# A change to a kernel

A Trainium2 kernel in raw Bass. Each change is traced through the code before it is run; then its result is given, and at the end why.

## The inputs

From the reference program:

~~~python
D_MODEL = 1024
BATCH = 1
SEQ = 256
DEPTH = 1
NSA_WIDTH = D_MODEL // 2
POOL_WIDTH = D_MODEL // 4
SGU_WIDTH = D_MODEL // 4
MIX_WIDTH = NSA_WIDTH + POOL_WIDTH + SGU_WIDTH
NSA_HEADS = 8
NSA_KV_GROUPS = 2
HEADS_PER_GROUP = NSA_HEADS // NSA_KV_GROUPS
HEAD_DIM = NSA_WIDTH // NSA_HEADS
KV_WIDTH = NSA_KV_GROUPS * HEAD_DIM
GATE_WIDTH = NSA_HEADS * 3
CMP_STRIDE = 16
CMP_LEN = 2 * CMP_STRIDE
CMP_HIDDEN = 2 * HEAD_DIM
SEL_BLOCK = 64
SEL_TOPK = 16
N_LOCAL_SEL = 2
SEL_RATIO = SEL_BLOCK // CMP_STRIDE
SEL_AGG = (1.0, 2.0, 2.0, 2.0, 1.0)
FORCE_SCORE = 1e9
WINDOW = 512
Q_BLOCK = 128
REL_BUCKETS = 32
REL_MAX_DIST = 1024
POOL_WINDOWS = (2, 4, 8, 16)
POOL_GROUPS = len(POOL_WINDOWS)
POOL_CH = POOL_WIDTH // POOL_GROUPS
SGU_GROUPS = 4
SGU_CH = SGU_WIDTH // SGU_GROUPS
SGU_CHUNK = 128
IN_WIDTHS = (NSA_WIDTH, KV_WIDTH, KV_WIDTH, KV_WIDTH, KV_WIDTH, KV_WIDTH, KV_WIDTH,
             GATE_WIDTH, POOL_WIDTH, SGU_WIDTH, SGU_WIDTH)
MEM_LEN = 256
def setup_inputs(seed=0):
    out = dict(first_inputs(seed))
    for name, value in second_inputs(seed + 1).items():
        if name != "x":
            out[name + "_2"] = value
    return out
def setup_inputs(seed=0):
    import zlib
    import numpy as np
    out = dict(_drawn_inputs(seed))
    spreads = {}
    factors = {'cmp_b1': 8.0,
     'cmp_b2': 8.0,
     'sgu_norm_b': 8.0,
     'conv_b': 6.794,
     'norm_mix_2': 5.807,
     'gdn_norm_2': 8.0,
     'dsa_q_norm_2': 8.0,
     'dsa_k_norm_2': 8.0,
     'conv_dw_b_2': 8.0,
     'conv_ln_g_2': 64.0,
     'conv_ln_b_2': 43.938,
     'norm_mem_2': 8.0,
     'norm_cross_2': 8.0,
     'xa_q_norm_2': 8.0,
     'xa_k_norm_2': 8.0,
     'norm_mlp_2': 15.185}
    for name, (base, spread) in spreads.items():
        noise = np.random.default_rng([zlib.crc32(name.encode()), seed]).standard_normal(out[name].shape)
        drawn = base * np.exp(spread * noise) if base else spread * noise
        out[name] = __import__('jax').numpy.asarray(drawn.astype(out[name].dtype))
    for name, factor in factors.items():
        out[name] = (out[name] * factor).astype(out[name].dtype)
    return out
~~~

## The kernel

This version passes the check below. Parts that the changes do not touch are left out, as marked.

~~~python
from contextlib import ExitStack
import numpy as np
# ... lines 3 to 8 stand in the diff
P = 128
SEQ = 256
TT = SEQ // P
D = 1024
KD = D // P
EPS = 1e-6
MASKED = -1e30
HEADS = 8
# ... lines 17 to 21 left out
NCMP = SEQ // CMP_STRIDE - 1
CMP_PAIRS = CMP_LEN // 2
MEM_HEADS = 4
FFN = ((11 * D // 4) // 128) * 128
FFN_PAIRS = FFN // P
# ... lines 27 to 31 left out
CHUNK = 64
# ... lines 33 to 38 left out
MLP_UNITS = 4 * D // 256
# ... lines 40 to 48 left out
def columns(spec):
    at, out = 0, {}
    for name, width in spec:
        out[name] = (at, at + width)
        at += width
    return out, at
PAR, NPAR = columns([
    ("gains", 8 * KD), ("cmp_pos", 2 * CMP_PAIRS), ("cmp_b1", 2), ("cmp_w2", 128), ("cmp_b2k", 1),
    ("cmp_b2v", 128), ("relb", HEADS), ("pool_w", 128), ("pool_scale", 2), ("sgu_g", 256), ("sgu_b", 256),
    ("sgu_wT", 512), ("sgu_bias", 256),
    ("conv_w", FFN_PAIRS * 6), ("conv_b", FFN_PAIRS * 2), ("gdn_conv", 48), ("a_log", 1), ("dt_bias", 1),
# ... lines 60 to 67 left out
GAIN = {n: i for i, n in enumerate(["mix", "memkv", "mem", "ffn", "mix2", "mem2", "cross", "mlp"])}
def shape_constants():
    c = np.zeros((P, NCON), np.float32)
    def put(name, a):
        lo, hi = CON[name]
        c[:a.shape[0], lo:hi] = a.reshape(a.shape[0], hi - lo)
# ... lines 74 to 88 left out
    for g, w in enumerate(POOL_WINDOWS):
# ... lines 90 to 98 left out
    return h
RING = 5
# ... lines 101 to 106 stand in the diff
STATS = [(n, t) for n in ("mix", "memkv", "out_post", "mem", "wo_post", "ffn", "down_post", "mix2", "mem2", "cross", "mlp") for t in range(TT)] + [
    ("sgu", t) for t in range(TT)]
NSTAT = len(STATS)
def plan():
    tiles = [("bias_row",), ("bias_cmp",)]
    def norm(stage):
        tiles.extend(("normT", stage, t, half) for t in range(TT) for half in range(2))
# ... lines 114 to 128 left out
    norm("ffn")
    tiles.extend(("up", j) for j in range(FFN_PAIRS))
# ... lines 131 to 144 left out
    tiles.extend((n, t) for n in ("kA", "vA", "kk", "qk") for t in range(TT))
# ... lines 146 to 163 left out
    norm("mlp")
    tiles.extend(("m1", j) for j in range(MLP_UNITS))
    units = ["q0", "q1", "kcvc", "ksvs", "kwvw", "gates", "pool", "u", "v", "cmp_w1k", "cmp_w1v"]
    for product in ("mk", "mv", "out", "mq", "wo"):
        units += [(product, c) for c in range(4)]
    for j in range(FFN_PAIRS + DOWN_LAG):
        if j < FFN_PAIRS:
            units.append(("up", j))
        if j >= DOWN_LAG and j % 2 == 1:
            units.append(("down", (j - DOWN_LAG) // 2))
    units += ["cq", "ck", "ab", "ug0", "ug1"] + [("qkv", i) for i in range(6)] + [("z", 0), ("z", 1)]
    units += [("xk", 0), ("xk", 1), ("xv", 0), ("xv", 1)] + [("out2", i) for i in range(4)]
    units += [("xq", 0), ("xq", 1), ("xwo", 0), ("xwo", 1)]
    for j in range(MLP_UNITS + MLP_LAG):
        if j < MLP_UNITS:
            units.append(("m1", j))
        if j >= MLP_LAG:
            units.append(("m2", j - MLP_LAG))
    fills = []
    for product in ("mv", "o", "out", "wo", "down", "xv", "out2", "xwo", "m2"):
        fills += [(product, i) for i in range(2 if product in ("o", "xv") else 4)]
    return tiles, units, fills
def block_kernel(nc, a, out):
    ctx = ExitStack()
    with ctx:
        def sb(name, shape):
            return ctx.enter_context(nc.sbuf_tensor(name, shape, F32))
        def sem(name):
            return ctx.enter_context(nc.semaphore(name))
        ring = sb("weight_ring", [P, RING, 2048])
        x = sb("x_res", [P, TT, D])
        xn = sb("x_normed", [P, TT, D])
        hT = sb("hT", [P, KD, SEQ])
        mixT = sb("mixT", [P, KD, SEQ])
        par = sb("par", [P, NPAR])
        con = sb("con", [P, NCON])
# ... lines 200 to 206 stand in the diff
        def parc(name):
            return par[:, PAR[name][0]:PAR[name][1]]
        def conc(name):
            return con[:, CON[name][0]:CON[name][1]]
        def cut(at, *shape):
            n = int(np.prod(shape))
            assert at + n <= ARENA
            v = arena[:, at:at + n]
            if len(shape) == 1:
# ... lines 216 to 221 stand in the diff
        ident = conc("ident")
        gains = parc("gains").rearrange("p (s k) -> p s k", k=KD)
        tiles, units, fills = plan()
        TILE = {n: i for i, n in enumerate(tiles)}
        UNIT = {n: i for i, n in enumerate(units)}
        FILL = {n: i for i, n in enumerate(fills)}
        tile_full = sem("tile_full")
        tile_read = [sem(f"tile_read{b}") for b in range(NB)]
        acc_full = sem("acc_full")
        acc_read = sem("acc_read")
        unit_loaded = [sem(f"unit_loaded{s}") for s in range(RING)]
        unit_spent = sem("unit_spent")
# ... lines 234 to 237 left out
        def drained(name):
            return tile_read[TILE[name] % NB], TILE[name] // NB + 1
        def reader(name):
            return tile_read[TILE[name] % NB]
        def acc(name):
            return accs[FILL[name] % 4]
        def acc_filled(name):
            return acc_full, FILL[name] + 1
        def acc_drained(name):
            return acc_read, FILL[name] + 1
        def weights(name, *shape):
            v = ring[:, UNIT[name] % RING, :]
# ... lines 250 to 255 stand in the diff
        consts_in = sem("consts_in")
        x_in = [sem(f"x_in{t}") for t in range(TT)]
# ... lines 258 to 280 left out
        gated = sem("ffn_gated")
# ... lines 282 to 314 left out
        conv_mix = sem("conv_mix_ready")
        o_mix = sem("gdn_mix_ready")
# ... lines 317 to 322 stand in the diff
        pairs = cut(3072, 2, GROUPS, SEQ)
        blocks = cut(4096, 2, CMP_PAIRS, GROUPS, NCMP)
# ... lines 325 to 342 left out
        kmT = cut(16384, KD, SEQ)
        vm = cut(18432, TT, D)
# ... lines 345 to 349 left out
        pool_d = cut(19552, 2, SEQ)
        qmT = cut(0, KD, SEQ)
# ... lines 352 to 360 stand in the diff
        dqT = cut(1024, 2, SEQ)
        dqiT = cut(1536, 2, SEQ)
# ... lines 363 to 396 left out
        xqT = cut(4096, XA_HEADS, SEQ)
        xq_sq = cut(5120, XA_HEADS, SEQ)
# ... lines 399 to 406 stand in the diff
            chunk2[f"xk{i}"] = (xkT[:, 2 * i:2 * i + 2, :], mixT[:, 2 * i:2 * i + 2, :], 1.0 / P, EPS, "xk_norm")
        for i in range(4):
# ... lines 409 to 414 left out
        ACROSS = {n: i for i, n in enumerate(chunk2)}
        STATI = {n: i for i, n in enumerate(STATS)}
# ... lines 417 to 419 left out
        hT_free = {"mix": None, "memkv": full(("v",)), "mem": acc_filled(("mv", 3)), "ffn": full(("mq", 3))}
        hT_free.update({"mix2": full(("up", FFN_PAIRS - 1)), "mem2": full(("z", 1)), "cross": acc_filled(("xv", 1)),
                        "mlp": full(("xq", 1))})
        LAST_OF_UNIT = {u: full((u,)) for u in ("q0", "q1", "kcvc", "ksvs", "kwvw", "gates", "pool", "u", "v")}
        LAST_OF_UNIT.update({"cmp_w1k": full(("cmp_h",)), "cmp_w1v": full(("cmp_h",))})
        LAST_OF_UNIT.update({u: full(u) for u in units if u in TILE})
        LAST_OF_UNIT.update({u: full((u,)) for u in ("cq", "ck", "ug0", "ug1")})
        LAST_OF_UNIT["ab"] = full(("widx",))
        spent = 0
        last_unit = {}
        for u in units:
            if isinstance(u, tuple) and u not in TILE:
                last_unit[u[0]] = u
        SPENT = {}
        for u in units:
            if u in LAST_OF_UNIT:
                continue
            product = u[0]
            if last_unit[product] == u:
                LAST_OF_UNIT[u] = acc_filled((product, 1 if product == "xv" else 3))
            else:
                spent += 1
                SPENT[u] = spent
                LAST_OF_UNIT[u] = (unit_spent, spent)
# ... lines 444 to 451 left out
        def source(u):
            at = {"q0": 0, "q1": 256, "kcvc": 512, "ksvs": 768, "kwvw": 1024, "gates": 1280, "pool": 1304,
                  "u": 1560, "v": 1816}
            if u in at:
                n = 24 if u == "gates" else 256
                return (KD, n), cols(w_in, at[u], n)
# ... lines 458 to 460 left out
            if u in at2:
                lo, n = at2[u]
                return (KD, n), cols(w_in2, lo, n)
            kind, i = u
            wide = {"mk": "w_mk", "mq": "w_mq"}
            tall = {"mv": "w_mv", "out": "w_out", "wo": "w_mo", "down": "w_down"}
            if kind in wide:
                return (KD, 256), cols(a[wide[kind]].rearrange("(k p) c -> p k c", p=P), 256 * i, 256)
            if kind in tall:
                return (2, D), rows(a[tall[kind]], i)
            if kind == "up":
                return (KD, 256), cols(w_up, 256 * i, 256)
            if kind == "qkv":
                return (KD, 256), cols(w_in2, 256 * i, 256)
            if kind == "z":
                return (KD, 256), cols(w_in2, 1536 + 256 * i, 256)
            if kind == "xk":
                return (KD, 256), cols(xa_wkv, 256 * i, 256)
            if kind == "xv":
                return (4, 512), xa_wkv[:, 4 * i:4 * i + 4, 512:1024]
            if kind == "xq":
                return (KD, 256), cols(a["xa_wq"].rearrange("(k p) c -> p k c", p=P), 256 * i, 256)
            if kind == "m1":
                return (KD, 256), cols(a["mlp_w1"].rearrange("(k p) c -> p k c", p=P), 256 * i, 256)
            return (2, D), rows(a[{"out2": "w_out2", "xwo": "xa_wo", "m2": "mlp_w2"}[kind]], i)
        block = ctx.enter_context(nc.Block())
        @block.sync
        def _(sp):
# ... lines 489 to 495 stand in the diff
            sp.dma_start(x[:, 1, :], a["x"][P:2 * P, :]).then_inc(x_in[1], 16)
            for u in units:
                load(u)
            for t in range(TT):
                sp.wait_ge(*acc_drained(("m2", 2 * t + 1)))
                sp.dma_start(out[P * t:P * t + P, :], x[:, t, :]).then_inc(out_done, 16)
            sp.wait_ge(out_done, 16 * TT)
        @block.gpsimd
        def _(pool):
            chain = [0]
            def link(ins):
                chain[0] += 1
                ins.then_inc(pool_chain, 1)
                pool.wait_ge(pool_chain, chain[0])
# ... lines 510 to 512 left out
            def rstd(name, halves, n=D):
# ... lines 514 to 518 left out
            def load_post_gain(n):
# ... lines 520 to 522 left out
                pool.dma_start(post_gain[:, :], bass.AP(tensor=g.tensor, offset=g.offset, ap=[[0, P], [1, D]])).then_inc(gain_in, 16)
# ... lines 524 to 540 left out
            for g, w in enumerate(POOL_WINDOWS):
                dst = spare[g]
                link(pool.tensor_tensor(dst[:, :, 16:272], src[:, :, 16:272], src[:, :, 16 - w // 2:272 - w // 2], ALU.add))
                half = slice(64 * (g % 2), 64 * (g % 2) + 64)
                link(pool.tensor_copy(pool_s[half, g // 2, :], dst[half, g // 2, 16:272]))
                src = dst
            link(pool.tensor_tensor(pool_s, pool_s, conc("inv_count").rearrange("p (c t) -> p c t", c=2), ALU.mult))
            pool.tensor_tensor(pool_d, pool_s, pool_a[:, :, 16:272], ALU.subtract).then_inc(pooled, 1)
# ... lines 549 to 554 left out
            for name in STATS:
                if name[0] in ("mem2", "cross", "mlp"):
# ... lines 557 to 559 left out
                if name in (("mem", 1), ("ffn", 1)):
# ... lines 561 to 565 left out
            for t in range(TT):
                pool.wait_ge(picked, t + 1)
                link(pool.tensor_scalar(dmask[t], idx_score[t], -3.2e38, 1.0, ALU.is_le, ALU.subtract))
# ... lines 569 to 580 left out
            for stage in ("cross", "mlp"):
                for t in range(TT):
                    rstd((stage, t), False)
        @block.scalar
        def _(act):
            chain = [0]
            def link(ins):
                chain[0] += 1
                ins.then_inc(act_chain, 1)
                act.wait_ge(act_chain, chain[0])
            def square(name, views):
                if STATI[name]:
                    act.wait_ge(squares, STATI[name])
                for j, v in enumerate(views):
                    ins = act.activation(junk[:, 0:v.shape[-1]], v, ACT.Square, accum_out=stat(name, j))
# ... lines 596 to 598 left out
            def drain(name, dst, src, func=ACT.Copy, **kw):
# ... lines 600 to 610 left out
            act.wait_ge(*full(("normT", "mix", 1, 1)))
# ... lines 612 to 617 left out
            for j, u in enumerate(("ksvs", "kwvw")):
                name = (u,)
                drain(name, keysT[:, j, :], bank(name)[:, 0:SEQ])
                act.activation(values[:, j, :, :], bank(name)[:, SEQ:512].rearrange("p (t d) -> p t d", t=TT),
                               ACT.Copy).then_inc(reader(name), 1)
# ... lines 623 to 652 left out
            for t in range(TT):
                for half in range(2):
                    f = ("mv", 2 * t + half)
                    act.wait_ge(*acc_filled(f))
                    act.activation(vm[:, t, 512 * half:512 * half + 512], acc(f)[:, :], ACT.Copy).then_inc(acc_read, 1)
            for i in range(2):
                f = ("o", i)
                act.wait_ge(*acc_filled(f))
                act.activation(mixT[:, 2 * i:2 * i + 2, :], acc(f)[:, :].rearrange("p (c t) -> p c t", c=2),
                               ACT.Copy).then_inc(acc_read, 1)
            def post_squares(product, stage):
                for t in range(TT):
                    act.wait_ge(*acc_filled((product, 2 * t + 1)))
                    square((stage, t), [acc((product, 2 * t + half))[:, :] for half in range(2)])
            def next_squares(stage, n_updates):
                for t in range(TT):
                    act.wait_ge(x_done, n_updates + t + 1)
                    square((stage, t), [x[:, t, :]])
# ... lines 671 to 675 left out
            for t in range(TT):
                for hp in range(2):
# ... lines 678 to 681 left out
                        ins = act.activation(mprobs[t][:, h, :], bank(("ms", t, hp))[:, SEQ * j:SEQ * j + SEQ], ACT.Exp,
                                             bias=msoft[:, t, 0, h:h + 1], accum_out=msoft[:, t, 1, h:h + 1])
# ... lines 684 to 691 stand in the diff
                name = ("up", j)
                act.wait_ge(*full(name))
                if j >= 3:
                    act.wait_ge(gated, j - 2)
                for g in range(2):
                    ins = act.activation(conv[j % 3][:, g, :], bank(name)[:, SEQ * g:SEQ * g + SEQ], ACT.Identity,
                                         scale=cw[:, j, g, 2:3], bias=cb[:, j, g:g + 1])
                ins.then_inc(tap2, 1)
            def gate_gelu(j):
                act.wait_ge(*drained(("up", j)))
                if j >= 2:
                    act.wait_ge(gated, j - 1)
# ... lines 704 to 710 stand in the diff
            next_squares("mix2", 4)
            def across_squares(tag):
                raw, sq = chunk2[tag][:2]
                act.activation(sq, raw, ACT.Square).then_inc(across_sq, 1)
# ... lines 715 to 722 left out
            act.activation(kidxT, bank(("ck",))[:, SEQ:512], ACT.Copy).then_inc(reader(("ck",)), 1)
# ... lines 724 to 731 left out
            act.activation(dv, bank(("dk",))[:, SEQ:SEQ + P].rearrange("p (t d) -> p t d", t=TT), ACT.Copy
# ... lines 733 to 737 left out
            def gdn_last_tap(i):
                name = ("qkv", i)
                act.wait_ge(*full(name))
                for c in range(2):
                    ins = act.activation(qkv[:, 2 * i + c, :], bank(name)[:, SEQ * c:SEQ * c + SEQ], ACT.Copy,
# ... lines 743 to 767 left out
            act.wait_ge(*full(("normT", "mix2", 1, 1)))
# ... lines 769 to 780 left out
            for t in range(TT):
                act.wait_ge(*acc_filled(("xv", t)))
                act.activation(xv[:, t, :], acc(("xv", t))[:, :], ACT.Copy).then_inc(acc_read, 1)
# ... lines 784 to 815 left out
            act.activation(conv_sq, conv_y, ACT.Square).then_inc(conv_sq_ready, 1)
# ... lines 817 to 833 left out
            def squares_of_sum(product, stage):
                for t in range(TT):
                    act.wait_ge(*acc_drained((product, 2 * t + 1)))
                    square((stage, t), [x[:, t, :]])
# ... lines 838 to 846 left out
            for t in range(TT):
                for hp in range(2):
# ... lines 849 to 852 left out
                        ins = act.activation(xprobs[t][:, h, :], bank(("xs", t, hp))[:, SEQ * j:SEQ * j + SEQ], ACT.Exp,
                                             bias=xsoft[:, t, 0, h:h + 1], accum_out=xsoft[:, t, 1, h:h + 1])
# ... lines 855 to 865 stand in the diff
            def link(ins):
                chain[0] += 1
                ins.then_inc(dve_chain, 1)
                dve.wait_ge(dve_chain, chain[0])
            def scale_rows(stage, src):
# ... lines 871 to 876 stand in the diff
                    dve.wait_ge(*free)
                for t in range(TT):
                    for half in range(2):
                        name = ("normT", stage, t, half)
                        dve.wait_ge(*full(name))
                        g = gains[:, GAIN[stage], 4 * half:4 * half + 4].unsqueeze(2).broadcast_to([P, 4, P])
# ... lines 883 to 888 stand in the diff
            dve.tensor_copy(cmp_bias, bank(("bias_cmp",))[:, 0:240].rearrange("p (t c h) -> p t h c", t=TT, c=NCMP)
                            ).then_inc(reader(("bias_cmp",)), 1)
# ... lines 891 to 907 left out
            for t in range(TT):
                dve.wait_ge(sgu_rstd, t + 1)
                link(dve.tensor_scalar(v_n[:, t, :], v_g[:, t, :], stat(("sgu", t)), stat(("sgu", t), 1),
                                       ALU.subtract, ALU.mult))
# ... lines 912 to 916 left out
            for j in range(4):
                rows_j = slice(32 * j, 32 * j + NCMP)
# ... lines 919 to 921 left out
            for t in range(TT):
# ... lines 923 to 925 left out
                for g in range(GROUPS):
                    name = ("cmp_s", t, g)
                    hs = slice(HG * g, HG * g + HG)
# ... lines 929 to 990 left out
            def post_norm(product, stage, n_gain):
                dve.wait_ge(gain_in, 16 * n_gain)
                for t in range(TT):
                    dve.wait_ge(rstd_ready, STATI[(stage, t)] + 1)
                    for half in range(2):
                        c = slice(512 * half, 512 * half + 512)
                        dve.scalar_tensor_tensor(out=xn[:, t, c], in0=acc((product, 2 * t + half))[:, :],
                                                 scalar=stat((stage, t)), in1=post_gain[:, c], op0=ALU.mult,
# ... lines 999 to 1018 left out
            for t in range(TT):
                for hp in range(2):
                    name = ("mpT", t, hp)
                    dve.wait_ge(*full(name))
# ... lines 1023 to 1028 stand in the diff
            cw = parc("conv_w").rearrange("p (j g w) -> p j g w", g=2, w=3)
            def taps(j):
                name = ("up", j)
                dve.wait_ge(tap2, j + 1)
                for s in (1, 2):
                    for g in range(2):
                        c = conv[j % 3][:, g, s:SEQ]
# ... lines 1036 to 1038 left out
                        link(ins)
                ins.then_inc(reader(name), 1)
            def gate_times_value(j):
# ... lines 1042 to 1051 stand in the diff
            scale_rows("mix2", lambda t: x[:, t, :])
            drain_norm("mix2")
            link(dve.memset(y_pad[:, :, 0:CONV_TAPS - 1], 0.0))
# ... lines 1055 to 1096 left out
            def topk_round(t, last):
# ... lines 1098 to 1100 left out
                if last:
# ... lines 1102 to 1111 left out
            while taps_left:
# ... lines 1113 to 1121 left out
            dve.tensor_tensor(by_chunk(last_less), by_chunk(dec)[:, :, CHUNK - 1:CHUNK].broadcast_to([4, NCHUNK, CHUNK]),
                              by_chunk(dec), ALU.subtract).then_inc(decay_sum, 1)
# ... lines 1124 to 1234 left out
            while taps31[0] < CONV_TAPS:
# ... lines 1236 to 1245 left out
            for n in range(NCHUNK):
                t, r = n // 2, slice(CHUNK * (n % 2), CHUNK * (n % 2) + CHUNK)
# ... lines 1248 to 1256 left out
                if n < NCHUNK - 1:
# ... lines 1258 to 1261 left out
                    else:
                        for h in range(GDN_HEADS):
                            at = CHUNK * n + CHUNK - 1
                            ins = dve.scalar_tensor_tensor(out=state[:, h, :], in0=state[:, h, :],
                                                           scalar=exp_decay[:, h, at:at + 1], in1=heads(name)[:, h, :],
# ... lines 1267 to 1273 left out
            def add_product(product):
                for t in range(TT):
                    for half in range(2):
                        f = (product, 2 * t + half)
                        c = slice(512 * half, 512 * half + 512)
                        dve.wait_ge(*acc_filled(f))
                        dve.tensor_tensor(x[:, t, c], acc(f)[:, :], x[:, t, c], ALU.add).then_inc(acc_read, 1)
# ... lines 1281 to 1298 left out
            for t in range(TT):
                for hp in range(2):
                    name = ("xpT", t, hp)
# ... lines 1302 to 1315 stand in the diff
            def open_tile(name):
                i = TILE[name]
                if i >= NB:
                    pe.wait_ge(tile_read[i % NB], i // NB)
                return banks[i % NB]
            def norm_T(stage, first):
                for t in range(TT):
                    pe.wait_ge(normed, first + t + 1)
                    for half in range(2):
                        ps = open_tile(("normT", stage, t, half))
                        for k in range(4):
                            c = P * (4 * half + k)
                            ins = pe.transpose(ps[:, P * k:P * k + P], xn[:, t, c:c + P], ident)
                        ins.then_inc(tile_full, 1)
            def wide(out, w, lo, n=P, src=None):
                for k in range(KD):
                    ins = pe.matmul(out, w[:, k, lo:lo + n], (hT if src is None else src)[:, k, :], start=(k == 0), stop=(k == KD - 1))
                return ins
            def tall(out, w, lo, n, t):
                for k in range(KD):
                    ins = pe.matmul(out, hT[:, k, P * t:P * t + P], w[:, k, lo:lo + n], start=(k == 0), stop=(k == KD - 1))
                return ins
            def pair_of_chunks(name, unit):
                ps = open_tile(name)
                pe.wait_ge(*loaded(unit))
# ... lines 1341 to 1346 stand in the diff
                for kk in range(nk):
                    for t in range(TT):
                        for half in range(2):
                            ins = pe.matmul(acc((product, 2 * t + half))[:, :], lhs(kk, t),
                                            w[:, kk, 512 * half:512 * half + 512], start=(first and kk == 0),
                                            stop=(last and kk == nk - 1))
                            if last and kk == nk - 1:
                                ins.then_inc(acc_full, 1)
                if not last:
                    ins.then_inc(unit_spent, 1)
# ... lines 1357 to 1359 left out
            def product(name, unit, src):
                open_product(name)
                for i in range(4):
                    product_unit(name, (unit, i), i == 0, i == 3, lambda kk, t: src[:, 2 * i + kk, P * t:P * t + P])
# ... lines 1364 to 1370 left out
            for t in range(TT):
                for c in range(NCMP):
                    lo = SEQ - 1 + P * t - (CMP_STRIDE * c + CMP_LEN - 1)
                    at = (t * NCMP + c) * HEADS
                    ins = pe.matmul(ps[:, at:at + HEADS], hots[0:REL_BUCKETS + 1, lo:lo + P], relb, start=True, stop=True)
            ins.then_inc(tile_full, 1)
            norm_T("mix", 0)
            for stage_tile in (("normT", "mix", t, half) for t in range(TT) for half in range(2)):
                pe.wait_ge(*drained(stage_tile))
            pair_of_chunks(("q0",), "q0")
            pair_of_chunks(("q1",), "q1")
            pair_of_chunks(("kcvc",), "kcvc")
            for u in ("ksvs", "kwvw"):
                ps = open_tile((u,))
                pe.wait_ge(*loaded(u))
                w = weights(u, KD, 256)
# ... lines 1387 to 1391 left out
            pe.wait_ge(*loaded("gates"))
            for t in range(TT):
                ins = tall(ps[:, 24 * t:24 * t + 24], weights("gates", KD, 24), 0, 24, t)
            ins.then_inc(tile_full, 1)
            pair_of_chunks(("pool",), "pool")
            pair_of_chunks(("u",), "u")
            ps = open_tile(("v",))
            pe.wait_ge(*loaded("v"))
            for t in range(TT):
                ins = tall(ps[:, SEQ * t:SEQ * t + SEQ], weights("v", KD, 256), 0, 256, t)
# ... lines 1402 to 1404 left out
            for kv, u in enumerate(("cmp_w1k", "cmp_w1v")):
                pe.wait_ge(*loaded(u))
                w = weights(u, CMP_PAIRS, P)
# ... lines 1408 to 1423 left out
            def head_rows(h):
                return slice(DK * (h // HG), DK * (h // HG) + DK)
# ... lines 1426 to 1451 left out
            for h in range(4):
                for t in range(TT):
                    at = SEQ * (h // 2) + P * t
# ... lines 1455 to 1458 left out
            for t in range(TT):
                for half in range(2):
                    pe.wait_ge(*drained(("normT", "memkv", t, half)))
            for c in range(4):
                pair_of_chunks(("mk", c), ("mk", c))
            product("mv", "mv", hT)
# ... lines 1465 to 1471 left out
            def probs_T(h):
                for t in range(TT):
                    pe.wait_ge(weighed, 1 + t * (HEADS + 1) + h + 1)
                    ps = open_tile(("pT", t, h))
                    for j in range(2):
                        for s in range(t + 1):
                            at = P * (j * (t + 1) + s)
                            ins = pe.transpose(ps[:, at:at + P], probs[t][h][:, j, P * s:P * s + P], ident)
                    ins.then_inc(tile_full, 1)
            def attend(h):
# ... lines 1482 to 1490 left out
                o = acc(f)[DK * (h % 2):DK * (h % 2) + DK, SEQ * (c % 2):SEQ * (c % 2) + SEQ]
# ... lines 1492 to 1495 left out
                r = slice(32 * (h % HG), 32 * (h % HG) + NCMP)
                return pe.matmul(o, cmp_v[r, DK * g:DK * g + DK], cmp_pT[r, g, :], start=False, stop=True)
            for h in range(HEADS + 1):
                if h < HEADS:
                    probs_T(h)
                if h >= 1:
                    attend(h - 1).then_inc(acc_full if (h - 1) % 4 == 3 else heads_done, 1)
# ... lines 1503 to 1508 left out
            for t in range(TT):
                for half in range(2):
                    pe.wait_ge(*drained(("normT", "mem", t, half)))
            for c in range(4):
                pair_of_chunks(("mq", c), ("mq", c))
# ... lines 1514 to 1525 left out
            for t in range(TT):
                for hp in range(2):
                    pe.wait_ge(weighed, TT * (HEADS + 1) + 2 * t + hp + 1)
                    ps = open_tile(("mpT", t, hp))
                    for j in range(2):
                        for s in range(TT):
                            at = P * (2 * j + s)
                            ins = pe.transpose(ps[:, at:at + P], mprobs[t][:, 2 * hp + j, P * s:P * s + P], ident)
# ... lines 1534 to 1543 left out
                                        mprobsT[:, c, s, :], start=(s == 0), stop=(s == TT - 1))
                ins.then_inc(tile_full, 1)
            for c in range(4):
# ... lines 1547 to 1564 stand in the diff
                        pe.wait_ge(*drained(("normT", stage, t, half)))
            def across_sum(tag):
                pe.wait_ge(across_sq, ACROSS[tag] + 1)
# ... lines 1568 to 1576 left out
            drained_norm("mix2")
            pair_of_chunks(("cq",), "cq")
            ps = open_tile(("ck",))
            pe.wait_ge(*loaded("ck"))
            w = weights("ck", KD, 192)
# ... lines 1582 to 1585 left out
            pe.wait_ge(*loaded("ab"))
            w = weights("ab", KD, 12)
# ... lines 1588 to 1593 left out
            pair_of_chunks(("ug0",), "ug0")
            pair_of_chunks(("ug1",), "ug1")
# ... lines 1596 to 1614 left out
            pair_of_chunks(("qkv", 0), ("qkv", 0))
            across_sum("dq")
            across_sum("dk")
            for t in range(TT):
                for par in range(2):
# ... lines 1620 to 1622 left out
                    r = slice(DK * par, DK * par + DK)
# ... lines 1624 to 1627 left out
            for i in range(1, 6):
                pair_of_chunks(("qkv", i), ("qkv", i))
            for i in range(2):
                pair_of_chunks(("z", i), ("z", i))
            norm_T("mem2", 10)
            drained_norm("mem2")
            for i in range(2):
                pair_of_chunks(("xk", i), ("xk", i))
            pe.wait_ge(acc_read, FILL[("xv", 0)])
            for i in range(2):
                pe.wait_ge(*loaded(("xv", i)))
                w = weights(("xv", i), 4, 512)
                for kk in range(4):
                    for t in range(TT):
                        ins = pe.matmul(acc(("xv", t))[:, :], hT[:, 4 * i + kk, P * t:P * t + P], w[:, kk, :],
                                        start=(i == 0 and kk == 0), stop=(i == 1 and kk == 3))
                        if i == 1 and kk == 3:
                            ins.then_inc(acc_full, 1)
                if i == 0:
                    ins.then_inc(unit_spent, 1)
# ... lines 1648 to 1659 left out
            for t in range(TT):
                pe.wait_ge(d_weighed, t + 1)
                for par in range(2):
                    ps = open_tile(("dpT", t, par))
                    for j in range(2):
                        for s in range(t + 1):
                            at = P * (j * (t + 1) + s)
# ... lines 1667 to 1682 left out
            for t in range(TT):
                for kind in range(4):
                    at = 16 * t + 4 * kind
# ... lines 1686 to 1749 left out
            for n in range(NCHUNK):
                t, lo = n // 2, CHUNK * (n % 2)
                r = slice(lo, lo + CHUNK)
# ... lines 1753 to 1780 left out
            drained_norm("cross")
            for i in range(2):
                pair_of_chunks(("xq", i), ("xq", i))
# ... lines 1784 to 1794 left out
            for t in range(TT):
                for hp in range(2):
                    pe.wait_ge(x_weighed, 2 * t + hp + 1)
                    ps = open_tile(("xpT", t, hp))
                    for j in range(2):
                        for s in range(TT):
                            at = P * (2 * j + s)
                            ins = pe.transpose(ps[:, at:at + P], xprobs[t][:, 2 * hp + j, P * s:P * s + P], ident)
# ... lines 1803 to 1815 left out
                pe.wait_ge(*drained(("xo", c)))
            open_product("xwo")
# ... lines 1818 to 1833 stand in the diff
        lo, hi = spec[name]
        v = np.asarray(v)
        c[:v.shape[0], lo:hi] = v.reshape(v.shape[0], hi - lo)
# ... lines 1837 to 1842 left out
def small_parameters(i):
# ... lines 1844 to 1846 left out
    both["gains"] = np.stack([by_partition(a(n), KD) for n in (
# ... lines 1848 to 1862 left out
    both["conv_w"] = a("conv_w")[0].reshape(3, 2, FFN_PAIRS, P).transpose(3, 2, 1, 0)
    both["conv_b"] = a("conv_b")[0].reshape(2, FFN_PAIRS, P).transpose(2, 1, 0)
# ... lines 1865 to 1880 left out
def kernel(**inputs):
# ... lines 1882 to 1885 left out
    q = w_in[:, :512].reshape(D, GROUPS, HG, DK).transpose(0, 2, 1, 3).reshape(D, 512)
    w_up = i["w_up"][0].reshape(D, 2, FFN_PAIRS, P).transpose(0, 2, 1, 3).reshape(D, 2 * FFN)
# ... lines 1888 to 1900 left out
    for n, v in arrays.items():
        v = np.ascontiguousarray(v)
        feed[f"in_{n}"] = v
        args[n] = nc.dram_tensor(f"in_{n}", v.shape, mybir.dt.from_np(v.dtype), kind="ExternalInput").ap()
    out = nc.dram_tensor("out_x", (SEQ, D), F32, kind="ExternalOutput").ap()
    block_kernel(nc, args, out)
    r = run_bass_kernel_spmd(nc, [feed], core_ids=[0])
    return r.results[0]["out_x"].reshape(1, SEQ, D)
~~~

## The check

Each version is built for the chip and then run in the instruction-level simulator with its race detector on. The run must end, and the outputs must be finite and agree with the reference within bounds. A version can fail by a data race, a semaphore race, a deadlock, NaN or inf, wrong values, a read of memory that it has not written, or a refusal by the build. The simulator fills memory that was never written with NaN and refuses most reads of bytes that still belong to an earlier tile.

## Change 1, to the kernel above

~~~diff
--- before.py
+++ after.py
@@ -3,6 +3,7 @@
 import concourse.bass as bass
 from concourse import mybir
 F32 = mybir.dt.float32
+F32R = mybir.dt.float32r
 ALU = mybir.AluOpType
 ACT = mybir.ActivationFunctionType
 AX = mybir.AxisListType.X
@@ -101,6 +102,9 @@
 DOWN_LAG = 2
 NB = 4
 ARENA = 24576
+SPLIT_PRODUCTS = ("up", "down", "m1", "m2")
+SPLIT_STAGES = ("ffn", "mlp")
+SPLIT_RING = 3
 TOPK_ROUNDS = DSA_TOPK // 8
 MLP_LAG = 2
 MEM_DIM = D // MEM_HEADS
@@ -200,7 +204,11 @@
         post_gain = sb("post_gain", [P, D])
         junk = sb("act_junk", [P, D])
         stats = sb("stats", [P, 2 * NSTAT])
-        arena = sb("arena", [P, ARENA])
+        with nc.sbuf_tensor("arena", [P, ARENA], F32) as arena:
+            pass
+        SPLIT_AT = 4096
+        sb("arena_below_split", [P, SPLIT_AT])
+        split = ctx.enter_context(nc.sbuf_tensor("split_operands", [P, ARENA - SPLIT_AT], F32R))
         banks = [ctx.enter_context(nc.psum_tensor(f"work{b}", [P, 512], F32)) for b in range(NB)]
         accs = [ctx.enter_context(nc.psum_tensor(f"acc{b}", [P, 512], F32)) for b in range(4)]
         bias_rows_dram = nc.dram_tensor("bias_rows_scratch", [HEADS, DIST_COLS], F32, kind="Internal").ap()
@@ -216,6 +224,12 @@
                 return v
             names = "abcd"[:len(shape)]
             return v.rearrange(f"p ({' '.join(names)}) -> p {' '.join(names)}", **dict(zip(names, shape)))
+        def cut_split(at, *shape):
+            n = int(np.prod(shape))
+            assert at >= SPLIT_AT and at + n <= ARENA
+            names = "abcd"[:len(shape)]
+            return split[:, at - SPLIT_AT:at - SPLIT_AT + n].rearrange(
+                f"p ({' '.join(names)}) -> p {' '.join(names)}", **dict(zip(names, shape)))
         def eps_col(v):
             k = CON["eps"][0] + EPS_VALUES.index(v)
             return con[:, k:k + 1]
@@ -250,6 +264,18 @@
             n = int(np.prod(shape))
             names = "abcd"[:len(shape)]
             return v[:, 0:n].rearrange(f"p ({' '.join(names)}) -> p {' '.join(names)}", **dict(zip(names, shape)))
+        split_units = [u for u in units if u[0] in SPLIT_PRODUCTS]
+        SPLIT = {u: i for i, u in enumerate(split_units)}
+        high_ready = sem("weights_high_ready")
+        low_ready = sem("weights_low_ready")
+        h_high = sem("h_high_ready")
+        h_low = sem("h_low_ready")
+        def split_before(name):
+            return SPLIT[name] - 1 if name in SPLIT else -1
+        def split_weights(name, *shape):
+            names = "abcd"[:len(shape)]
+            return split_ring[SPLIT[name] % SPLIT_RING].rearrange(
+                f"p s ({' '.join(names)}) -> p s {' '.join(names)}", **dict(zip(names, shape)))
         def loaded(name):
             return unit_loaded[UNIT[name] % RING], 16 * (UNIT[name] // RING + 1)
         params_in = sem("params_in")
@@ -317,6 +343,7 @@
         x_max = sem("cross_neg_max")
         x_weighed = sem("cross_probs_weighed")
         relu_sq = sem("mlp_squared")
+        relu_high = sem("mlp_square_high")
         mix_tail = sem("mix_tail_ready")
         qT = cut(0, 4, SEQ)
         toeplitz = cut(1024, HEADS, SEQ)
@@ -352,9 +379,12 @@
         mprobs = [cut(2048 + 1024 * t, MEM_HEADS, SEQ) for t in range(TT)]
         mprobsT = cut(4096, MEM_HEADS, TT, SEQ)
         msoft = cut(6144, TT, 3, MEM_HEADS)
-        conv = [cut(8192 + 512 * i, 2, SEQ) for i in range(3)]
-        act_g = [cut(9728 + 256 * i, SEQ) for i in range(2)]
-        prod = [cut(10240 + 256 * i, SEQ) for i in range(4)]
+        conv = [cut(0 + 512 * i, 2, SEQ) for i in range(3)]
+        act_g = [cut(1536 + 256 * i, SEQ) for i in range(2)]
+        prod = [cut(2048 + 256 * i, SEQ) for i in range(2)]
+        prod_s = [cut_split(4096 + 512 * i, 2, SEQ) for i in range(4)]
+        hT_s = cut_split(16384, 2, KD, SEQ)
+        split_ring = [cut_split(at, 2, 2048) for at in (12288, 20480, 8192)]
         cqT = cut(0, 2, SEQ)
         ckvT = cut(512, SEQ)
         kidxT = cut(768, SEQ)
@@ -399,8 +429,9 @@
         xsoft = cut(6144, TT, 2, XA_HEADS)
         xprobs = [cut(6656 + 1024 * t, XA_HEADS, SEQ) for t in range(TT)]
         xprobsT = cut(8704, XA_HEADS, TT, SEQ)
-        relu_h = [cut(10752 + 512 * i, 2, SEQ) for i in range(2)]
-        relu2 = [cut(11776 + 512 * i, 2, SEQ) for i in range(3)]
+        relu_h = [cut(0 + 512 * i, 2, SEQ) for i in range(2)]
+        relu2 = [cut(1024 + 512 * i, 2, SEQ) for i in range(2)]
+        relu2_s = [cut_split(4096 + 1024 * i, 2, 2, SEQ) for i in range(3)]
         chunk2 = {"dq": (dqT, dsq, 1.0, 64 * EPS, "dq_norm"),
                   "dk": (dkT, dsk, 1.0 / 64, EPS, "dk_norm")}
         for i in range(2):
@@ -489,7 +520,8 @@
             def load(u):
                 i = UNIT[u]
                 if i >= RING:
-                    sp.wait_ge(*LAST_OF_UNIT[units[i - RING]])
+                    held = units[i - RING]
+                    sp.wait_ge(*((low_ready, SPLIT[held] + 1) if held in SPLIT else LAST_OF_UNIT[held]))
                 shape, src = source(u)
                 sp.dma_start(weights(u, *shape), src).then_inc(unit_loaded[i % RING], 16)
             sp.dma_start(x[:, 0, :], a["x"][0:P, :]).then_inc(x_in[0], 16)
@@ -684,8 +716,26 @@
                     ins.then_inc(reader(("ms", t, hp)), 1)
             for c in range(4):
                 drain(("mo", c), mixT[:, 2 * c:2 * c + 2, :], halves(("mo", c))).then_inc(reader(("mo", c)), 1)
+            split_done = [0]
+            def high_parts(upto):
+                while split_done[0] < min(upto + 1, len(split_units)):
+                    i = split_done[0]
+                    u = split_units[i]
+                    act.wait_ge(*loaded(u))
+                    if i >= SPLIT_RING:
+                        act.wait_ge(*LAST_OF_UNIT[split_units[i - SPLIT_RING]])
+                    act.activation(split_ring[i % SPLIT_RING][:, 0, :], weights(u, 2048), ACT.Copy).then_inc(high_ready, 1)
+                    split_done[0] += 1
+            def high_rows(stage):
+                for t in range(TT):
+                    for half in range(2):
+                        act.wait_ge(*drained(("normT", stage, t, half)))
+                        act.activation(hT_s[:, 0, 4 * half:4 * half + 4, P * t:P * t + P],
+                                       hT[:, 4 * half:4 * half + 4, P * t:P * t + P], ACT.Copy).then_inc(h_high, 1)
+            high_parts(2)
             post_squares("wo", "wo_post")
             next_squares("ffn", 2)
+            high_rows("ffn")
             cw = parc("conv_w").rearrange("p (j g w) -> p j g w", g=2, w=3)
             cb = parc("conv_b").rearrange("p (j g) -> p j g", g=2)
             def last_tap(j):
@@ -704,7 +754,9 @@
                 act.activation(act_g[j % 2], conv[j % 3][:, 0, :], ACT.Gelu_apprx_tanh).then_inc(gate_act, 1)
             for j in range(FFN_PAIRS + 1):
                 if j < FFN_PAIRS:
+                    high_parts(SPLIT[("up", j)] + 2)
                     last_tap(j)
+                    high_parts(split_before(("up", j + 1)) + 2)
                 if j >= 1:
                     gate_gelu(j - 1)
             post_squares("down", "down_post")
@@ -855,11 +907,19 @@
                     ins.then_inc(reader(("xs", t, hp)), 1)
             for c in range(2):
                 drain(("xo", c), mixT[:, 2 * c:2 * c + 2, :], halves(("xo", c))).then_inc(reader(("xo", c)), 1)
+            high_parts(SPLIT[("m1", 0)] + 2)
             squares_of_sum("xwo", "mlp")
+            high_rows("mlp")
             for j in range(MLP_UNITS):
+                high_parts(SPLIT[("m1", j)] + 2)
                 if j >= 2:
                     act.wait_ge(relu_sq, j - 1)
                 drain(("m1", j), relu_h[j % 2], halves(("m1", j)), ACT.Relu).then_inc(reader(("m1", j)), 1)
+                act.wait_ge(*drained(("m1", j)))
+                if j >= 3:
+                    act.wait_ge(unit_spent, SPENT[("m2", j - 3)])
+                act.activation(relu2_s[j % 3][:, 0], relu_h[j % 2], ACT.Square).then_inc(relu_high, 1)
+                high_parts(split_before(("m1", j + 1)) + 2)
         @block.vector
         def _(dve):
             chain = [0]
@@ -871,6 +931,7 @@
                 for t in range(TT):
                     dve.wait_ge(rstd_ready, STATI[(stage, t)] + 1 - 0)
                     dve.tensor_scalar(xn[:, t, :], src(t), stat((stage, t)), None, ALU.mult).then_inc(normed, 1)
+            n_parts = [0]
             def drain_norm(stage):
                 free = hT_free[stage]
                 if free is not None:
@@ -883,6 +944,13 @@
                         dve.tensor_tensor(hT[:, 4 * half:4 * half + 4, P * t:P * t + P],
                                           bank(name)[:, :].rearrange("p (k t) -> p k t", k=4), g,
                                           ALU.mult).then_inc(reader(name), 1)
+                if stage in SPLIT_STAGES:
+                    for t in range(TT):
+                        for half in range(2):
+                            n_parts[0] += 1
+                            dve.wait_ge(h_high, n_parts[0])
+                            at = slice(4 * half, 4 * half + 4), slice(P * t, P * t + P)
+                            dve.tensor_tensor(hT_s[:, 1, *at], hT[:, *at], hT_s[:, 0, *at], ALU.subtract).then_inc(h_low, 1)
             dve.wait_ge(*full(("bias_row",)))
             dve.tensor_copy(bias_rows[0:HEADS, :], bank(("bias_row",))[0:HEADS, 0:384]).then_inc(reader(("bias_row",)), 1)
             dve.wait_ge(*full(("bias_cmp",)))
@@ -1023,6 +1091,15 @@
                     dve.tensor_copy(mprobsT[:, 2 * hp:2 * hp + 2, :, P * t:P * t + P],
                                     bank(name)[:, :].rearrange("p (h s t) -> p h s t", h=2, s=TT)
                                     ).then_inc(reader(name), 1)
+            split_done = [0]
+            def low_parts(upto):
+                while split_done[0] < min(upto + 1, len(split_units)):
+                    i = split_done[0]
+                    dve.wait_ge(high_ready, i + 1)
+                    dve.tensor_tensor(split_ring[i % SPLIT_RING][:, 1, :], weights(split_units[i], 2048),
+                                      split_ring[i % SPLIT_RING][:, 0, :], ALU.subtract).then_inc(low_ready, 1)
+                    split_done[0] += 1
+            low_parts(2)
             post_norm("wo", "wo_post", 2)
             scale_rows("ffn", lambda t: x[:, t, :])
             drain_norm("ffn")
@@ -1042,10 +1119,15 @@
                 dve.wait_ge(gate_act, j + 1)
                 if j >= 4:
                     dve.wait_ge(unit_spent, SPENT[("down", (j - 4) // 2)])
-                dve.tensor_tensor(prod[j % 4], act_g[j % 2], conv[j % 3][:, 1, :], ALU.mult).then_inc(gated, 1)
+                dve.tensor_tensor(prod_s[j % 4][:, 0, :], act_g[j % 2], conv[j % 3][:, 1, :], ALU.mult)
+                link(dve.tensor_tensor(prod[j % 2], act_g[j % 2], conv[j % 3][:, 1, :], ALU.mult))
+                dve.tensor_tensor(prod_s[j % 4][:, 1, :], prod[j % 2], prod_s[j % 4][:, 0, :], ALU.subtract
+                                  ).then_inc(gated, 1)
             for j in range(FFN_PAIRS + 1):
                 if j < FFN_PAIRS:
+                    low_parts(SPLIT[("up", j)] + 2)
                     taps(j)
+                    low_parts(split_before(("up", j + 1)) + 2)
                 if j >= 1:
                     gate_times_value(j - 1)
             post_norm("down", "down_post", 3)
@@ -1302,14 +1384,17 @@
                     dve.wait_ge(*full(name))
                     dve.tensor_copy(xprobsT[:, 2 * hp:2 * hp + 2, :, P * t:P * t + P],
                                     bank(name)[:, :].rearrange("p (h s t) -> p h s t", h=2, s=TT)).then_inc(reader(name), 1)
+            low_parts(SPLIT[("m1", 0)] + 2)
             add_product("xwo")
             scale_rows("mlp", lambda t: x[:, t, :])
             drain_norm("mlp")
             for j in range(MLP_UNITS):
+                low_parts(SPLIT[("m1", j)] + 2)
                 dve.wait_ge(*drained(("m1", j)))
-                if j >= 3:
-                    dve.wait_ge(unit_spent, SPENT[("m2", j - 3)])
-                dve.tensor_tensor(relu2[j % 3], relu_h[j % 2], relu_h[j % 2], ALU.mult).then_inc(relu_sq, 1)
+                link(dve.tensor_tensor(relu2[j % 2], relu_h[j % 2], relu_h[j % 2], ALU.mult))
+                dve.wait_ge(relu_high, j + 1)
+                dve.tensor_tensor(relu2_s[j % 3][:, 1], relu2[j % 2], relu2_s[j % 3][:, 0], ALU.subtract).then_inc(relu_sq, 1)
+                low_parts(split_before(("m1", j + 1)) + 2)
             add_product("m2")
         @block.tensor
         def _(pe):
@@ -1341,6 +1426,32 @@
                 w = weights(unit, KD, 256)
                 wide(ps[:, 0:SEQ], w, 0)
                 wide(ps[:, SEQ:512], w, P).then_inc(tile_full, 1)
+            def split_matmul(out, lhs, rhs, start, stop):
+                for n, (p, q) in enumerate(((0, 0), (0, 1), (1, 0))):
+                    ins = pe.matmul(out, lhs(p), rhs(q), start=(start and n == 0), stop=(stop and n == 2))
+                return ins
+            def split_pair(name):
+                ps = open_tile(name)
+                pe.wait_ge(low_ready, SPLIT[name] + 1)
+                w = split_weights(name, KD, 256)
+                for c in range(2):
+                    for k in range(KD):
+                        ins = split_matmul(ps[:, SEQ * c:SEQ * c + SEQ], lambda p: w[:, p, k, P * c:P * c + P],
+                                           lambda p: hT_s[:, p, k, :], k == 0, k == KD - 1)
+                ins.then_inc(tile_full, 1)
+            def split_product_unit(unit, first, last, lhs):
+                pe.wait_ge(low_ready, SPLIT[unit] + 1)
+                w = split_weights(unit, 2, D)
+                for kk in range(2):
+                    for t in range(TT):
+                        for half in range(2):
+                            ins = split_matmul(acc((unit[0], 2 * t + half))[:, :], lambda p: lhs(p, kk, t),
+                                               lambda p: w[:, p, kk, 512 * half:512 * half + 512], first and kk == 0,
+                                               last and kk == 1)
+                            if last and kk == 1:
+                                ins.then_inc(acc_full, 1)
+                if not last:
+                    ins.then_inc(unit_spent, 1)
             def product_unit(product, unit, first, last, lhs, nk=2):
                 pe.wait_ge(*loaded(unit))
                 w = weights(unit, nk, 2048 // nk)
@@ -1547,18 +1658,16 @@
                 pe.wait_ge(*drained(("mo", c)))
             product("wo", "wo", mixT)
             norm_T("ffn", 6)
-            for t in range(TT):
-                for half in range(2):
-                    pe.wait_ge(*drained(("normT", "ffn", t, half)))
+            pe.wait_ge(h_low, 4)
             open_product("down")
             for j in range(FFN_PAIRS + DOWN_LAG):
                 if j < FFN_PAIRS:
-                    pair_of_chunks(("up", j), ("up", j))
+                    split_pair(("up", j))
                 if j >= DOWN_LAG and j % 2 == 1:
                     i = (j - DOWN_LAG) // 2
                     pe.wait_ge(gated, 2 * i + 2)
-                    product_unit("down", ("down", i), i == 0, i == FFN_PAIRS // 2 - 1,
-                                 lambda kk, t: prod[(2 * i + kk) % 4][:, P * t:P * t + P])
+                    split_product_unit(("down", i), i == 0, i == FFN_PAIRS // 2 - 1,
+                                       lambda p, kk, t: prod_s[(2 * i + kk) % 4][:, p, P * t:P * t + P])
             def drained_norm(stage):
                 for t in range(TT):
                     for half in range(2):
@@ -1818,16 +1927,16 @@
             for i in range(2):
                 product_unit("xwo", ("xwo", i), i == 0, i == 1, lambda kk, t: mixT[:, 2 * i + kk, P * t:P * t + P])
             norm_T("mlp", 14)
-            drained_norm("mlp")
+            pe.wait_ge(h_low, 8)
             open_product("m2")
             for j in range(MLP_UNITS + MLP_LAG):
                 if j < MLP_UNITS:
-                    pair_of_chunks(("m1", j), ("m1", j))
+                    split_pair(("m1", j))
                 if j >= MLP_LAG:
                     i = j - MLP_LAG
                     pe.wait_ge(relu_sq, i + 1)
-                    product_unit("m2", ("m2", i), i == 0, i == MLP_UNITS - 1,
-                                 lambda kk, t: relu2[i % 3][:, kk, P * t:P * t + P])
+                    split_product_unit(("m2", i), i == 0, i == MLP_UNITS - 1,
+                                       lambda p, kk, t: relu2_s[i % 3][:, p, kk, P * t:P * t + P])
 def pack(n, spec, parts):
     c = np.zeros((P, n), np.float32)
     for name, v in parts.items():
~~~

### Trace

1. Hunks in order.
- Constants: `F32R`, `SPLIT_PRODUCTS`, `SPLIT_STAGES`, `SPLIT_RING = 3`.
- Arena: the handle is made and released, then `arena_below_split` (4096 columns) and `split_operands` (20480 columns, F32R) are allocated. `cut_split` is added.
- `split_units`, `SPLIT`, four semaphores, `split_before`, `split_weights`, and `relu_high`.
- Layout: `conv`, `act_g`, `prod` move to 0..2560; `prod_s` 4096..6144; `hT_s` 16384..20480; `split_ring` at 12288, 20480, 8192. `relu_h`, `relu2` move to 0..2048; `relu2_s` 4096..7168.
- SP: a slot held by a split unit is released by `low_ready`.
- ACT: `high_parts`, `high_rows`, and a Square into `relu2_s`.
- DVE: `low_parts`, the low half of `hT_s`, and low parts of `prod_s` and `relu2_s`.
- PE: `split_matmul`, `split_pair`, `split_product_unit`; waits on `h_low` replace the norm-drain waits.

2. Arena. 4096 + 20480 = 24576 = `ARENA`, so growth is zero. If the released bytes are handed out again in order, `cut` and `cut_split` name the same offsets. That depends on the allocator, which no printed line contradicts. `prod_s` ends at 6144, `hT_s` at 20480, and the three ring slots at 16384, 24576 and 12288. These are mutually disjoint, and `conv`, `act_g` and `prod` lie below 4096.

3. Operand legality. Split matmuls take F32R on both sides: the stationary operand has 128 columns, the moving one 256 or 512, and the output is fp32 in one PSUM bank. The three products of a group use `start` only at `n == 0` of the first k and `stop` only at `n == 2` of the last. In `split_pair`, c=1 starts after c=0 ends, in the same bank. By the Trainium skill's PSUM page its clear removes bits and not data, so the finished c=0 half survives. Nothing is found here.

4. First use of the split ring in the ffn stage. ACT reaches `high_parts(2)` after draining every `mo`, so PE has read `mprobsT`, and `vm` is finished with. `loaded(("up", 2))` needs the slot of ("wo", 1), five units back, and PE spends that after `mo` alone. No cycle arises. `hT_s` overlays `kmT` and `vm`, and it is written later still. Any earlier tenants of 20480..24576 would stand on left-out lines, so no fault can be shown there.

5. Replacing the drain wait by `pe.wait_ge(h_low, 4)`. DVE's low subtraction reads `hT` after `h_high`, which ACT raises after `drained(normT)`. The value 4 covers 2 tiles × 2 halves, and 8 covers the mlp stage because `n_parts` continues across stages. Closed.

6. The gate on DVE: the first `prod_s` write has no increment. The next instruction writes `prod` and is linked, so the third reads after that completion. The Trainium skill says of VectorE that its queue is strict FIFO and that one intervening op removes the stale read. `prod_s[j % 4]` is guarded by `SPENT[("down", (j - 4) // 2)]`: at j=4 that is down 0, which read slots 0 and 1.

7. ffn split order. `FFN_PAIRS` = 22. The order is up0, up1, up2, up3, down0 (4), up4 (5), up5 (6), down1 (7). Up20 is 29, up21 is 30, down9 is 31, down10 is 32. ACT at j=1 makes part 3 after up0 is full. At j=4 it makes part 7 after down0 is spent, which needs `gated` 2; gate 1 was handled at j=2. At j=21, `high_parts(30 + 2)` reaches 32. The following `split_before(("up", 22))` gives -1 and makes nothing. Every ffn part, 0 to 32, is made, and `low_parts` has the same bounds.

8. SP release. Loading a unit whose slot is held by split index s waits for `low_ready` = s + 1. DVE is the only incrementer and works in index order. After the low part, neither ACT nor DVE reads that ring slot again, and PE reads `split_ring`. Closed.

9. mlp start. `SPLIT[("m1", 0)]` = 33. `high_parts(35)` follows the `xo` drains, so `xprobsT` at 8704..10752, under ring slot 2, has been read. Slots 0, 1 and 2 wait for units 30, 31 and 32. Loading m1 2 needs xq 1's slot, which is free by then. Closed.

10. mlp middle. The order is 33 m1 0, 34 m1 1, 35 m1 2, 36 m2 0, 37 m1 3, 38 m2 1; for j ≥ 2, m1 j is 31 + 2j, and m2 i is 36 + 2i. At j=3, `high_parts(39)` waits for unit 36 (m2 0) to be spent, which needs `relu_sq` 1, already given. The second call, `split_before(("m1", 4)) + 2` = 40, waits for m1 3 to be full. `relu2_s[0]` at j=3 waits for m2 0 spent before reuse. This proceeds.

11. mlp last trips. Is part 64 ever made? `MLP_UNITS` = 4·1024/256 = 16 and `MLP_LAG` = 2, so after m1 15 (61) come m2 13 (62), m2 14 (63) and m2 15 (64); `len(split_units)` = 65. At j=15, `high_parts(SPLIT[("m1", j)] + 2)` is `high_parts(63)`, whose loop runs while `split_done < 64`: its last part is 63. Then `split_before(("m1", 16))` is -1 because that name is not in `SPLIT`, so the call is `high_parts(1)` and does nothing. The scalar program ends there; the next line is `@block.vector`.

12. DVE has the same bounds: `low_parts(63)`, then `low_parts(1)`, then `add_product("m2")`. So `high_ready` and `low_ready` both stop at 64.

13. PE at j=17 runs `split_product_unit(("m2", 15), ...)`, whose first line is `pe.wait_ge(low_ready, SPLIT[unit] + 1)` = 65. Nothing can supply the 65th increment. The final matmuls never raise `acc_full` for m2, DVE waits in `add_product("m2")`, and SP waits on `acc_drained(("m2", 1))`. The ffn tail escaped because only two units, 31 and 32, follow up21; here three follow m1 15.

14. Weighing. The missing last split holds on every schedule. The allocator alias and unseen earlier arena tenants are only possible faults that would be met sooner. The forecast is a hang near the end of the mlp, with PE waiting for `low_ready` 65.

Verdict before the run: it deadlocks (chance of passing: 3 in 100).

### Result

The version deadlocked.

~~~text
DeadlockException: Deadlock detected!
simulate(): machine quiescent with 44 timeline(s) still parked — deadlock:
  core 0 I-2726: parked on SemWait { wait: SyncWait { sync_type: semaphore, id: 105, ant_name: Some("acc_full"), wait_mode: sem_ge_imm, wait_value: Some(29), wait_reg: None }, receive_overhead_ns: 7 }
  core 0 I-292: parked on SemWait { wait: SyncWait { sync_type: semaphore, id: 106, ant_name: Some("acc_read"), wait_mode: sem_ge_imm, wait_value: Some(30), wait_reg: None }, receive_overhead_ns: 0 }
  core 0 I-7302: parked on SemWait { wait: SyncWait { sync_type: semaphore, id: 114, ant_name: Some("weights_low_ready"), wait_mode: sem_ge_imm, wait_value: Some(65), wait_reg: None }, receive_overhead_ns: 29 }
[cut]
~~~

## Trying a fix

Steps 11 to 13 found this fault: I-7302 wants `weights_low_ready` 65 while part 64, ("m2", 15), is never split. I-2726 (`acc_full` 29) and I-292 (`acc_read` 30) follow from it. Both engines need a last call after their mlp loops.

~~~diff
--- before.py
+++ after.py
@@ -921,4 +921,5 @@
                 act.activation(relu2_s[j % 3][:, 0], relu_h[j % 2], ACT.Square).then_inc(relu_high, 1)
                 high_parts(split_before(("m1", j + 1)) + 2)
+            high_parts(len(split_units) - 1)
         @block.vector
         def _(dve):
@@ -1396,4 +1397,5 @@
                 dve.tensor_tensor(relu2_s[j % 3][:, 1], relu2[j % 2], relu2_s[j % 3][:, 0], ALU.subtract).then_inc(relu_sq, 1)
                 low_parts(split_before(("m1", j + 1)) + 2)
+            low_parts(len(split_units) - 1)
             add_product("m2")
         @block.tensor
~~~

Part 64 reuses the slot of part 61, m1 15, whose fill both mlp loops have already awaited, so the added calls close no cycle. `low_ready` then reaches 65 and the last m2 products can run. The ffn tail already makes parts up to 32. What remains is what the hang hid: the comparison of values with F32R splits, and any race in the instructions that had not yet run or reported only when the run ends. Neither seems likely. Chance of passing: 88 in 100.

The patched version passed the check.

The run confirms that the last part was the one missing, and that values and race checks hold in the simulator; the patched version was not run on a chip. The two added calls cure the fault and give up no part of the change. Another place would be the closing call of each mlp loop, with `len(split_units) - 1` as its bound when `j` is `MLP_UNITS - 1`. Neither call was tested alone.

## Why change 1 failed

The deciding rule is that a wait for a count hangs when the program holds fewer increments than it asks for. It comes from the code. Before the change PE waited on `loaded(unit)`, and SP loads every unit in `units`, so PE's waits for weights did not depend on how far a bound in an mlp loop reached. The Trainium skill's page on debugging hangs lists an unsatisfiable semaphore wait as a cause of a kernel hang, so a chip would hang too (not run).

The trace in hindsight. Steps 11 to 13 decided it, and their counts 65, 63, 64 and 65 recompute. False in step 10: "m2 i is 36 + 2i" fails for i = 14 and 15, which are 63 and 64, as step 11 has them; nothing rested on it. Step 2 rested on unseen allocator behaviour and step 4 left earlier arena tenants open; the patched version keeps both and ran clean in the simulator, which settles them there but not for a chip.

To carry over. When a stage that prepares operands ahead is driven from one unit kind's loop, compare the last index it reaches with the last index the consumer waits for, counting the units that follow that loop's final one.
